# A change to a kernel

A Trainium2 kernel in raw Bass. Each change is traced through the code before it is run; then its result is given, and at the end why.

## The inputs

From the reference program:

~~~python
D_MODEL = 1024
BATCH = 1
SEQ = 512
DEPTH = 1
SSD_EXPAND = 2
D_INNER = SSD_EXPAND * D_MODEL
SSD_HEAD_DIM = 64
SSD_HEADS = D_INNER // SSD_HEAD_DIM
SSD_GROUPS = 8
SSD_STATE = 128
SSD_CONV = 5
SSD_CHUNK = 128
CONV_DIM = D_INNER + 2 * SSD_GROUPS * SSD_STATE
ATTN_HEAD_DIM = 64
ATTN_Q_HEADS = D_MODEL // ATTN_HEAD_DIM
ATTN_KV_HEADS = 4
ATTN_WIDTH = ATTN_Q_HEADS * ATTN_HEAD_DIM
KV_WIDTH = ATTN_KV_HEADS * ATTN_HEAD_DIM
WINDOW = 128
BLOCK = 128
N_BUCKETS = 32
MAX_DISTANCE = 128
D_FF = 4 * D_MODEL
EPS = 1e-6
IN_SPLITS = (D_INNER, CONV_DIM, 2 * SSD_HEADS, ATTN_WIDTH, KV_WIDTH, KV_WIDTH, 2 * D_MODEL)
N_IN = sum(IN_SPLITS)
N_MEM = 256
MIX_WIDTH = D_MODEL
M_HEADS = 4
M_WIDTH = MIX_WIDTH // 2
M_DV = M_WIDTH // M_HEADS
M_DK = M_DV // 2
CONV_K = 4
CHUNK = 64
F_BIAS_LO = 3.0
F_BIAS_HI = 6.0
A_HEADS = 4
A_DV = 128
A_WIDTH = A_HEADS * A_DV
Q_LORA = 256
KV_LORA = 128
NOPE_DIM = 128
ROPE_DIM = 64
A_QK = NOPE_DIM + ROPE_DIM
ROPE_THETA = 10000.0
X_HEADS = 4
def setup_inputs(seed=0):
    out = dict(first_inputs(seed))
    for name, value in second_inputs(seed + 1).items():
        if name != "x":
            out[name + "_2"] = value
    return out
def setup_inputs(seed=0):
    import zlib
    import numpy as np
    out = dict(_drawn_inputs(seed))
    spreads = {}
    factors = {'d_skip': 2.787,
     'attn_sink': 8.0,
     'norm_mix_g_2': 4.614,
     'conv_b_2': 7.895,
     'b_igate_2': 64.0,
     'm_out_g_2': 8.0,
     'cq_norm_g_2': 8.0,
     'ckv_norm_g_2': 6.325,
     'qk_norm_q_2': 8.0,
     'qk_norm_k_2': 8.0,
     'a_out_g_2': 7.409,
     'norm_x_g_2': 8.0,
     'norm_mem_g_2': 8.0,
     'xq_norm_g_2': 8.0,
     'xk_norm_g_2': 8.0,
     'norm_ffn_g_2': 4.51}
    for name, (base, spread) in spreads.items():
        noise = np.random.default_rng([zlib.crc32(name.encode()), seed]).standard_normal(out[name].shape)
        drawn = base * np.exp(spread * noise) if base else spread * noise
        out[name] = __import__('jax').numpy.asarray(drawn.astype(out[name].dtype))
    for name, factor in factors.items():
        out[name] = (out[name] * factor).astype(out[name].dtype)
    return out
~~~

## The kernel

This version passes the check below. Parts that the changes do not touch are left out, as marked.

~~~python
from contextlib import ExitStack
import numpy as np
import concourse.bass as bass
from concourse import mybir
F32 = mybir.dt.float32
F32R = mybir.dt.float32r
I32 = mybir.dt.int32
ALU = mybir.AluOpType
ACT = mybir.ActivationFunctionType
AX = mybir.AxisListType
P = 128
S = 512
T = S // P
D = 1024
DB = D // P
EPS = 1e-6
NEG = -1e30
D_INNER, GROUPS, STATE, HEADS, HD = 2048, 8, 128, 32, 64
R = HEADS // GROUPS
# ... lines 20 to 36 left out
ARENA = 10240
PIECES = 4
def build_program(nc, io, out):
    ctx = ExitStack()
    with ctx:
        def sb(name, shape, dt=F32):
            return ctx.enter_context(nc.sbuf_tensor(name, shape, dt))
        semaphores = {}
        def sem(name):
            if name not in semaphores:
                semaphores[name] = ctx.enter_context(nc.semaphore(name))
            return semaphores[name]
        table = sb("rel_table", [P, 16])
        warm = sb("warm", [P, 1])
        one = sb("one", [P, 1])
        lstat = sb("latent_stats", [P, 64])
        ident = sb("ident", [P, P])
# ... lines 54 to 59 stand in the diff
        h_hi = sb("h_hi", [P, DB, S], F32R)
        h_lo = sb("h_lo", [P, DB, S], F32R)
        with nc.sbuf_tensor("a_free_hi", [P, 16, S], F32) as a_free_hi, nc.sbuf_tensor("a_free_lo", [P, 16, S], F32) as a_free_lo:
            pass
# ... lines 64 to 75 stand in the diff
        mem_dram = nc.dram_tensor("mem_features_saved", [P, DB * N_MEM], F32)
        def A(off, n):
            return arena[:, off:off + n]
# ... lines 79 to 169 left out
        class Linear:
            made = []
# ... lines 172 to 184 left out
        def column_panels(w, c0, n, width=256):
# ... lines 186 to 198 left out
        L_ssd = []
# ... lines 200 to 280 left out
        def dve_link(ins):
            steps["dve"] += 1
            ins.then_inc(dve_steps, 1)
            nc.vector.wait_ge(dve_steps, steps["dve"])
        def counted(semaphore, before):
            return lambda k: (semaphore, before + k + 1)
        def pe_panel(pe, L, i, j0, X, koff=0, ntok=S, only=None, ready=None, ks=None):
# ... lines 288 to 293 left out
            for j, off in enumerate(L.offs):
# ... lines 295 to 297 left out
                bank = banks[(L.b0 + j0 * L.nb + j) % 4]
# ... lines 299 to 310 left out
        def pe_panel_rows(pe, L, i, X, ready, koff=0):
# ... lines 312 to 326 left out
        def pe_panel_with_root(pe, L, i):
            pe_panel(pe, L, i, i, h_x, only=0)
            root_sum_pe(pe)
# ... lines 330 to 336 stand in the diff
            pe.wait_ge(split_ready, L.p0 + i + 1)
            for j in range(T // 2):
                if only is not None and j != only:
                    continue
# ... lines 341 to 346 stand in the diff
                        for n, (a, b) in enumerate(((xh, wh), (xl, wh), (xh, wl))):
                            mm = pe.matmul(banks[blk % 4][:, t * width:(t + 1) * width], a[:, k, tok], b,
                                           start=(k == 0 and n == 0), stop=(k == L.kb - 1 and n == 2))
                mm.then_inc(acc_ready, 1)
        def pe_linear(pe, L, X, koff=0, ntok=S, ready=None):
# ... lines 352 to 360 left out
        def acc(L, b, p0=0, p1=P, n=S):
# ... lines 362 to 364 left out
        def preload(act, func):
# ... lines 366 to 368 left out
            act.activation(warm[:], one[:], func).then_inc(warmed, 1)
        h_x = (h_hi, h_lo)
# ... lines 371 to 374 left out
        def pe_to_features(pe, src, tiles, nb, ring=banks[4:8], ready=None, first=0):
# ... lines 376 to 385 left out
        def act_to_features(act, dst, d0, nb, gain, tiles, ring=banks[4:8], first=0):
# ... lines 387 to 393 left out
        def dve_to_features(dve, dst, d0, nb, gain, tiles, ring=banks[4:8], first=0):
# ... lines 395 to 420 left out
        def dve_row_stats(dve, n, width, per=1):
# ... lines 422 to 428 left out
            dve.tensor_scalar(var[:, 0:n], src, 1.0 / width, EPS, ALU.mult, ALU.add).then_inc(rs_var, 1)
# ... lines 430 to 500 left out
        def unscaled_act(act, gain, ready, dst=h_x, slow=False):
            for b in range(DB):
                act.wait_ge(*ready(b))
                act.activation(dst[0][:, b, :], xT[:, b, :], ACT.Copy, scale=colv(gain, b)).then_inc(nx_hi, 1)
# ... lines 505 to 513 left out
        def unscaled_dve(dve, gain, b, dst=h_x):
            dve.wait_ge(nx_hi, nx_n["hd"] + 1)
            nx_n["hd"] += 1
            dve.scalar_tensor_tensor(dst[1][:, b, :], xT[:, b, :], colv(gain, b), dst[0][:, b, :].bitcast(F32), ALU.mult, ALU.subtract).then_inc(nx_lo, 1)
# ... lines 518 to 521 left out
        def residual_dve(dve, L, dst, gain, beside=None):
# ... lines 523 to 559 left out
        def start_pe(pe):
            pe.wait_ge(x_scaled, T)
            for b in range(DB + 1):
                if b < DB:
                    pe_to_features(pe, XIN, T, b + 1, first=b)
                if b:
                    pe_panel(pe, L_dt, 0, 0, h_x, ready=counted(tp_free, 0), ks=range(b - 1, b))
        def start_act(act):
            preload(act, ACT.Sqrt)
            act_row_stats(act, [(XIN[:, t, :], XSQUARE[:, t, :]) for t in range(T)], T, x_landed)
        def start_scale_act(act):
# ... lines 571 to 576 stand in the diff
            for t in range(2):
                dve.tensor_scalar(XIN[:, t, :], XIN[:, t, :], rstd[:, t:t + 1], None, ALU.mult).then_inc(x_scaled, 1)
            dve.wait_ge(cols_ready, 1)
            dve_to_features(dve, h_x, 0, DB, gain_of("pre_mix"), T)
# ... lines 581 to 600 left out
        def act_evac(act, L, dst):
            for b in range(L.n * L.nb):
                act.wait_ge(acc_ready, L.b0 + b + 1)
                act.activation(dst(b), acc(L, b), ACT.Copy).then_inc(acc_free, 1)
        o = 0
        DTA = A(o, 256); o += 256
        ADT = A(o, 256); o += 256
        OUTD = A(o, 256); o += 256
# ... lines 609 to 615 stand in the diff
        d_c_h = "p (d c h) -> p d c h"
        def dt_stage_pe(pe):
            ssd_block_pe(pe, 0, 0)
# ... lines 619 to 621 left out
            mm.then_inc(dt_pe, 1)
            pe.wait_ge(cols_ready, 2)
            ssd_block_pe(pe, 0, 1)
            ssd_block_pe(pe, 0, 2)
            pe.wait_ge(dt_dve, 3)
            adt = ADT.rearrange(c_h, c=T)
            for n, m in enumerate((m_le[:], m_ge[:], m_gt[:].bitcast(F32), m_lt[:].bitcast(F32))):
# ... lines 629 to 634 stand in the diff
            act.activation(tmps[7][:, 0:64], colv("a_log", 0, 64), ACT.Exp).then_inc(dt_act, 1)
            act.wait_ge(dt_dve, 1)
            act.activation(tmps[2], tmps[1], ACT.Exp).then_inc(dt_act, 1)
            act.wait_ge(dt_dve, 2)
            act.activation(tmps[4], tmps[3], ACT.Ln).then_inc(dt_act, 1)
            act.wait_ge(dt_pe, 2)
            act.activation(OUTD, banks[5][:, 0:256], ACT.Exp).then_inc(dt_act, 1)
            act.activation(STW, banks[5][:, 256:512], ACT.Exp).then_inc(dt_act, 1)
# ... lines 643 to 646 left out
            act.drain().then_inc(dt_act, 1)
# ... lines 648 to 655 left out
        def dt_stage_dve(dve):
            v, nab, e, u, lnu, d1, m, ea = tmps
            dve.wait_ge(cols_ready, 2)
            dve.wait_ge(dt_pe, 1)
            bias = colv("dt_bias", 0, 64).unsqueeze(1).broadcast_to([P, T, 64])
            dve_link(dve.tensor_tensor(v.rearrange(c_h, c=T), banks[4][:, 0:256].rearrange(c_h, c=T), bias, ALU.add))
            dve.scalar_tensor_tensor(nab, v, -1.0, v, ALU.mult, ALU.min).then_inc(dt_dve, 1)
            dve.wait_ge(dt_act, 2)
            dve.tensor_scalar(u, e, 1.0, None, ALU.add).then_inc(dt_dve, 1)
            dve.wait_ge(dt_act, 3)
            dve.wait_ge(dt_dve, 2)
            softplus_tail(dve, e, u, lnu, d1, m, nab)
            dve_link(dve.scalar_tensor_tensor(DTA, v, 0.0, nab, ALU.max, ALU.add))
# ... lines 669 to 678 stand in the diff
            for d in range(2):
                dve.tensor_tensor(stw[:, d], stw[:, d], dtv[:, :, d, :], ALU.mult)
        PB = [A(SSD_O, 3072).rearrange("p (b s) -> p b s", b=6), A(SSD_O + 3072, 3072).rearrange("p (b s) -> p b s", b=6)]
# ... lines 682 to 692 stand in the diff
        XTOK = [last2[0].rearrange(t_f, t=T), xa[:, 0:1024].rearrange(t_f, t=T)]
        ZTOK = [last2[1].rearrange(t_f, t=T), xa[:, 1024:2048].rearrange(t_f, t=T)]
# ... lines 695 to 698 left out
        def both_states(n):
            return HS[:, n:6 - n:5 - 2 * n, :]
# ... lines 701 to 707 stand in the diff
        hp = "p (h f) -> p h f"
        def head(ap, d, c, g):
            return ap.rearrange(d_c_h, d=2, c=T)[:, d, c, g * R:(g + 1) * R]
        def head_c(ap, d, c, g):
            return ap.rearrange(c_h, c=T)[:, c, d * 32 + g * R:d * 32 + (g + 1) * R]
        def over(ap, n):
            return ap.unsqueeze(2).broadcast_to([P, R, n])
        def masked(m):
            return m[:].unsqueeze(1).broadcast_to([P, R, P])
        def ssd_block(L3, b):
            return L3[b // 2], b % 2
        def conv_center_act(act, g, b):
            L, j = ssd_block(L_ssd[g], b)
            cb = conv_column(g, b)
            act.wait_ge(acc_ready, L.b0 + j + 1)
            act.activation(PB[g % 2][:, b, :], acc(L, j), ACT.Identity, scale=colv(f"conv_w{CONV // 2}", cb),
                           bias=colv("conv_b", cb)).then_inc(conv_raw, 1)
        def conv_column(g, b):
            return (16 + g, 24 + g, 2 * g, 2 * g + 1)[b]
        def conv_dve(dve, g, b):
            L, j = ssd_block(L_ssd[g], b)
            src, dst = acc(L, j), PB[g % 2][:, b, :]
            dve.wait_ge(conv_raw, 4 * g + b + 1)
            mid = CONV // 2
            others = [k for k in range(CONV) if k != mid]
            for k in others:
                s = k - mid
                lo, hi = max(0, -s), S - max(0, s)
                ins = dve.scalar_tensor_tensor(dst[:, lo:hi], src[:, lo + s:hi + s], colv(f"conv_w{k}", conv_column(g, b)), dst[:, lo:hi],
                                               ALU.mult, ALU.add)
                if k != others[-1]:
                    dve_link(ins)
            ins.then_inc(acc_free, 1)
        def conv_act(act, g, b):
            L, j = ssd_block(L_ssd[g], b)
            dst = PB[g % 2][:, b, :]
            if b < 4:
                act.wait_ge(acc_free, L.b0 + j + 1)
                act.activation(dst, dst, ACT.Silu).then_inc(conv_done, 1)
# ... lines 747 to 749 left out
        TOK = ((0, 4), (2, 7), (3, 5))
        def tok_pe(pe, g, which):
            for n in which:
                b, bank = TOK[n]
                pe.wait_ge(conv_done, 4 * g + b + 1)
                if g and n < 2:
                    pe.wait_ge(w2_done, 4 * g)
# ... lines 757 to 761 left out
        def tok_act(act, g, which):
            x_ = XTOK[g % 2]
            dsts = (btok, x_[:, :, 0:128], x_[:, :, 128:256])
            for n in which:
                b, bank = TOK[n]
                act.wait_ge(gt_ready, 3 * g + n + 1)
                act.activation(dsts[n], banks[bank][:].rearrange(t_f, t=T), ACT.Copy).then_inc(gt_done, 1)
# ... lines 769 to 783 left out
        def states_pe(pe, g):
            pe.wait_ge(gt_done, 3 * g + 3)
            pe.wait_ge(xw_done, g + 1)
            for n in range(3):
                for d in range(2):
                    mm = pe.matmul(STATE_BANK[n][:, d * 256:(d + 1) * 256], btok[:, chunk_of(d, n), :], state(d, n), start=True, stop=True)
# ... lines 790 to 795 stand in the diff
                    dve.tensor_copy(both_states(0), src).then_inc(st_done, 1)
                    continue
                dve.wait_ge(st_done, 3 * g + n)
                kept = CHD[:, n, :, g * R:(g + 1) * R].unsqueeze(3).broadcast_to([P, 2, R, HD])
# ... lines 800 to 822 stand in the diff
            u = 4 * g + c
            pe.wait_ge(st_done, 3 * g + 3)
# ... lines 825 to 833 left out
            pe.wait_ge(w2_done, u + 1)
            for h in range(R):
# ... lines 836 to 844 stand in the diff
        def chunk_steps_pool(pool, g, c):
# ... lines 846 to 875 stand in the diff
            dve.wait_ge(df_exp, u + 1)
            dve.wait_ge(df_ready, 2 * u + 2)
            cb = banks[7][:, 0:128].unsqueeze(1).broadcast_to([P, R, P])
            dve_link(dve.tensor_tensor(banks[4][:].rearrange(hl, h=R), ex, cb, ALU.mult))
            dve.wait_ge(dm_done, u + 1)
            dve.tensor_tensor(EX, banks[4][:], DM, ALU.mult).then_inc(w2_done, 1)
        def chunk_out_dve(dve, g, c):
# ... lines 883 to 886 left out
            decay = OUTD.rearrange(d_c_h, d=2, c=T)[:, d0:d1, c, g * R:(g + 1) * R].unsqueeze(3).broadcast_to([P, d1 - d0, R, HD])
            dve.wait_ge(y_ready, u + 1)
            dve.wait_ge(acc_free, L_ssd[g][2].b0 + 2)
# ... lines 890 to 926 left out
        def gate_act(act, L, b, dst, c0):
            act.wait_ge(acc_ready, L.b0 + b + 1)
            act.activation(dst, acc(L, b), ACT.Sigmoid, bias=colv("b_gate", c0 + b)).then_inc(acc_free, 1)
        def attn_gate_act(act, b):
# ... lines 931 to 937 stand in the diff
                pe_panel(pe, L_gate_ssd, b // 2, b // 2, h_x, only=b % 2, ks=ks)
                return
            L, j = ssd_block(L_ssd[g], b)
            if b < 4:
                pe_panel(pe, L, 0, 0, h_x, only=j, ks=ks)
            else:
                pe_panel_tokens(pe, L, 0, 0, h_x, only=j)
# ... lines 945 to 966 stand in the diff
            pe.wait_ge(y_done, 4 * GROUPS)
            gnorm_pe(pe, GROUPS - 1)
            pe_panel(pe, L_ssd_out, 0, 0, a_x, ks=range(0, 2 * GROUPS - 2))
        HIGH_BY_ACT = list(range(L_ssd[1][1].p0, L_gate_ssd.p0)) + [L_attn[1][0].p0, L_attn[1][1].p0] + [L_mlp[0][0][0].p0 + 1, L_u.p0 + 1] + [L.p0 for L in (L_va, L_low, L_vb, *L_gate_m)] + [L_out2.p0 + 2, L_out2.p0 + 3] + list(range(L_kx.p0, L_vx.p0 + 2))
        high_by_act, low_by_dve = sem("high_by_act"), sem("low_by_dve")
        LOW_SHARED = [L_attn[1][0].p0, L_out2.p0 + 2]
        def split_low_dve(dve, panel):
            slot, half = panel % 2, slice(DB * P, DB * 2 * P)
            dve.wait_ge(high_by_act, HIGH_BY_ACT.index(panel) + 1)
            dve.tensor_tensor(w_lo[:, slot, half], raw[:, slot, half], w_hi[:, slot, half].bitcast(F32), ALU.subtract).then_inc(low_by_dve, 1)
        def split_high_act(act, L, i=0):
# ... lines 978 to 980 left out
            act.activation(w_hi[:, slot, 0:size], raw[:, slot, 0:size], ACT.Copy).then_inc(high_by_act, 1)
# ... lines 982 to 987 stand in the diff
            conv_act(act, 0, 4)
            for g in range(GROUPS):
                conv_act(act, g, 5)
                tok_act(act, g, (0, 1))
# ... lines 992 to 1000 stand in the diff
                        split_high_act(act, L_ssd[g + 1][2])
                    if g + 2 < GROUPS and c == 2:
                        split_high_act(act, L_ssd[g + 2][0])
                    if g and c == 0:
                        act_to_features(act, a_x, 2 * g - 2, 2, gnorm_gain(g - 1), T, GN_RING)
# ... lines 1006 to 1014 stand in the diff
                        preload(act, ACT.Exp)
            gate_act(act, L_gate_ssd, 5, SSD_GATE[5], 0)
            preload(act, ACT.Sqrt)
            gnorm_act(act, GROUPS - 1)
            for b in range(6, DB):
                gate_act(act, L_gate_ssd, b, SSD_GATE[b], 0)
            act_to_features(act, a_x, 2 * GROUPS - 2, 2, gnorm_gain(GROUPS - 1), T, GN_RING)
# ... lines 1022 to 1031 stand in the diff
                    if g and c == 0:
                        dve_to_features(dve, a_x, 2 * g - 2, 2, gnorm_gain(g - 1), T, GN_RING)
# ... lines 1034 to 1039 stand in the diff
        YS = A(0, 4096).rearrange("p (b s) -> p b s", b=8)
        mixed = sem("mixed")
# ... lines 1042 to 1091 left out
        def attn_pe(pe, units, mem, hooks=None):
            n0 = at_base["pe"]
            at_base["pe"] += len(units)
            def scores(u):
                n = n0 + u
                if n >= 2:
                    pe.wait_ge(at_m, n - 1)
                w = units[u]
                if "q_ready" in w:
                    pe.wait_ge(*w["q_ready"])
                for i, (qT, kT) in enumerate(w["q"]):
                    mm = pe.matmul(score_bank[n % 2][:, 0:w["n"]], qT, kT, start=(i == 0), stop=(i == len(w["q"]) - 1))
                mm.then_inc(at_s, 1)
# ... lines 1105 to 1195 left out
        br_ready, br_done = sem("br_ready"), sem("br_done")
# ... lines 1197 to 1200 left out
        def bias_act(act):
            act.wait_ge(br_ready, 1)
            act.activation(bias_row[0:16, :], banks[7][0:16, :], ACT.Copy, scale=8.0).then_inc(br_done, 1)
            act.wait_ge(br_done, 1)
# ... lines 1205 to 1221 left out
        def window_units():
            units = []
            for g in range(KV_HEADS):
                for r in range(REP):
                    h = g * REP + r
                    for n in range(T):
                        k0, k1 = max(0, n - 1) * P, min(T, n + 2) * P
                        j0 = k0 - (n - 1) * P
# ... lines 1230 to 1267 left out
        def window_q_act(act, g, b):
            L = L_attn[g][0]
            act.wait_ge(acc_ready, L.b0 + b + 1)
            for i, rows in enumerate(HALVES):
                act.activation(QS[g % 2][rows, 2 * b + i, :], acc(L, b)[rows], ACT.Copy).then_inc(wq_hi, 1)
# ... lines 1273 to 1374 left out
        def mix_act(act):
            for b in range(DB):
                act.wait_ge(mixed, b + 1)
                act.activation(a_hi[:, 8 + b, :], YS[:, b, :], ACT.Copy).then_inc(mix_hi, 1)
            act.wait_ge(mix_lo, DB)
            act.dma_start(XAGAIN, x_in).then_inc(x_loaded, 16)
            for i, gains in enumerate((io["qk_norm_q_2"], io["qk_norm_k_2"])):
                act.dma_start(m_ge[:, i * ROPE:(i + 1) * ROPE], gains[0, NOPE:A_QK].partition_broadcast(P)).then_inc(gains_loaded, 16)
# ... lines 1383 to 1391 left out
        def mix_dve(dve):
            def low(b):
                dve.wait_ge(mix_hi, b + 1)
                dve.tensor_tensor(a_lo[:, 8 + b, :], YS[:, b, :], a_hi[:, 8 + b, :].bitcast(F32), ALU.subtract).then_inc(mix_lo, 1)
# ... lines 1396 to 1428 left out
        def mlp_act(act, k):
            for half in range(2):
                L1, L2 = L_mlp[k][half]
                def high(b):
                    act.wait_ge(acc_free, L1.b0 + b + 1)
                    act.activation(a_hi[:, b, :], SQR[b % 2], ACT.Copy).then_inc(ml_hi, 1)
# ... lines 1435 to 1453 left out
        def mlp_dve(dve, k):
            for half in range(2):
                L1, L2 = L_mlp[k][half]
                n0 = 32 * k + 16 * half
                def low(b):
                    dve.wait_ge(ml_hi, n0 + b + 1)
                    dve.tensor_tensor(a_lo[:, b, :], SQR[b % 2], a_hi[:, b, :].bitcast(F32), ALU.subtract).then_inc(ml_lo, 1)
# ... lines 1461 to 1483 left out
        def split_act(act, src, d, n=S):
            sp_n["act"] += 1
            act.activation(a_hi[:, d, 0:n], src, ACT.Copy).then_inc(sp_hi, 1)
        def split_dve(dve, src, d, n=S):
            sp_n["dve"] += 1
            dve.wait_ge(sp_hi, sp_n["dve"])
            dve.tensor_tensor(a_lo[:, d, 0:n], src, a_hi[:, d, 0:n].bitcast(F32), ALU.subtract).then_inc(sp_lo, 1)
# ... lines 1491 to 1494 left out
        RING = [A(2048, 512), A(2560, 512)]
# ... lines 1496 to 1503 left out
        CONV_IN = [a_free_hi[:, b, :] for b in (13, 14, 5, 6)]
# ... lines 1505 to 1530 left out
        QN, KN = a_free_hi[:, 4:8, :], a_free_lo[:, 4:8, :]
# ... lines 1532 to 1536 left out
        ml = {k: sem("ms_" + k) for k in ("gates", "rows", "rows_in", "conv", "uc", "qk", "act", "dve", "pe", "arg", "exp", "w", "num", "out", "sq", "inverse", "padded", "bc", "head", "ss", "root")}
# ... lines 1538 to 1561 left out
        def rope_tables_act(act):
            act.wait_ge(lt["ang"], 1)
            k, c = A(2176, 128), A(2304, 128)
            for dst, src, sign in ((SINM, k, -1.0), (SINP, k, 1.0), (COS, c, 1.0)):
                act.activation(dst.rearrange("p t f -> p (t f)"), src, ACT.Sin, scale=sign).then_inc(lt["sin"], 1)
# ... lines 1567 to 1584 left out
        def conv_dve2(dve):
# ... lines 1586 to 1588 left out
            for b in range(5):
                if b < 4:
                    dst, src = RING[b % 2], CONV_IN[b]
# ... lines 1592 to 1629 left out
        def gate_rows_dve(dve):
# ... lines 1631 to 1633 left out
            zero = cmask[0:4, 0:1].broadcast_to([4, S])
# ... lines 1635 to 1646 left out
        def tokens_act(act, L, i, dst, func=ACT.Copy, width=None, only=None):
            width = width or L.w
# ... lines 1649 to 1690 left out
        def q_block_act(act, i):
            t, j = i // 2, i % 2
            bank = acc(L_uq, i, 0, P, 384)
# ... lines 1694 to 1744 left out
        def turn_pe(pe, f):
# ... lines 1746 to 1749 left out
            bank = turned_bank(f)
# ... lines 1751 to 1763 left out
        def turned_act(act, f):
            act.wait_ge(lt["turn"], f + 1)
            bank = turned_bank(f)
# ... lines 1767 to 1769 left out
            else:
                dst, gain, t = (QN, "qn", f) if f < 4 else (KN, "kn", f - 6)
# ... lines 1772 to 1784 left out
        def mlstm_pe(pe):
# ... lines 1786 to 1821 left out
            mm.then_inc(ml["rows"], 1)
# ... lines 1823 to 1857 left out
        def mlstm_num_pe(pe, h, part=range(T)):
# ... lines 1859 to 1869 left out
        def mlstm_bc_pe(pe, h):
# ... lines 1871 to 1874 left out
            pe.matmul(BC[h % 2][:], ident[:, h:h + 1].broadcast_to([P, P]), DECAY_ROWS, start=True, stop=True).then_inc(ml["bc"], 1)
        def mlstm_arg_dve(dve, h):
            dve.wait_ge(ml["bc"], h + 1)
            blocks = "p (t f) -> p t f"
            dve.tensor_tensor(MDIAG[h % 2].rearrange(blocks, t=T), BC[h % 2][:].rearrange(blocks, t=T),
                              MMASK.unsqueeze(1).broadcast_to([P, T, P]), ALU.add).then_inc(ml["arg"], 1)
# ... lines 1881 to 1890 left out
        def mlstm_act(act):
# ... lines 1892 to 1930 left out
            act.wait_ge(ml["rows"], 1)
# ... lines 1932 to 2022 left out
        def latent_units():
            units = []
            for h in range(A_HEADS):
                rows = slice(64 * (h % 2), 64 * (h % 2) + 64)
# ... lines 2027 to 2087 left out
        def heads_query_pool(pool):
# ... lines 2089 to 2091 left out
            for h in range(M_HEADS):
                rows = (m_lt[:, 64:65], m_gt[:, 63:64])[h % 2].bitcast(F32)
                pool.tensor_tensor(Q_PADDED[:, h, :], QM[:, h // 2, :], rows.broadcast_to([P, S]), ALU.mult).then_inc(ml["padded"], 1)
        def memory_pool(pool):
# ... lines 2096 to 2099 left out
            for k in parts:
                pool.tensor_tensor(h_hi[:, k, 0:N_MEM], memory[:, k], one[:].unsqueeze(2).broadcast_to([P, 2, N_MEM]), ALU.mult).then_inc(mem_hi, 1)
# ... lines 2102 to 2175 left out
        def key_act(act, i):
            bank = acc(L_kx, i)
            act.wait_ge(acc_ready, L_kx.b0 + i + 1)
            act.activation(XKT[:, :, i * 256:(i + 1) * 256], bank.rearrange("p (t f) -> p t f", t=X_TILES), ACT.Copy)
            act.activation(K_SQ[i], bank, ACT.Square).then_inc(acc_free, 1)
# ... lines 2181 to 2235 left out
        def cross_dve(dve):
            residual_dve(dve, L_out2, a_upper_x, "norm_x", lambda d: split_low_dve(d, L_out2.p0 + 2))
            t_h_f = "p t (h f) -> p t h f"
            for i in range(2):
                dve.wait_ge(acc_free, L_kx.b0 + i + 1)
                dve.tensor_reduce(lstat[:, 4 * i:4 * i + 4], K_SQ[i].rearrange("p (n f) -> p n f", f=X_HD), AX.X, ALU.add).then_inc(xk_red, 1)
# ... lines 2242 to 2247 left out
            for i in range(2):
                for b in (2 * i, 2 * i + 1):
                    dve.wait_ge(acc_free, L_qx.b0 + b + 1)
                    dve.tensor_reduce(lstat[:, 8 + 4 * b:12 + 4 * b], Q_SQ[b].rearrange("p (n f) -> p n f", f=X_HD), AX.X, ALU.add).then_inc(xq_red, 1)
# ... lines 2252 to 2269 left out
        def _(sp):
            cols_sync(sp, first_cols, first_cols_loaded)
            for L in Linear.made:
# ... lines 2273 to 2275 left out
                def load(i, j0):
# ... lines 2277 to 2280 left out
                    dst = raw[:, slot, 0:L.kb * L.w].rearrange("p (k n) -> p k n", k=L.kb)
                    if L.pieces:
                        for at, k, width, c, n, src in L.pieces:
                            part = raw[:, slot, at:at + k * width].rearrange("p (k n) -> p k n", k=k)[:, :, c:c + n]
                            sp.dma_start(part, src).then_inc(raw_landed[slot], 16)
                    elif L.parts == 1:
                        sp.dma_start(dst, L.src(i)).then_inc(raw_landed[slot], 16)
                    else:
                        for half, src in enumerate(L.src(i)):
                            n = L.w // 2
                            sp.dma_start(dst[:, :, half * n:(half + 1) * n], src).then_inc(raw_landed[slot], 16)
# ... lines 2292 to 2299 left out
        def _(pool):
# ... lines 2301 to 2309 left out
            pool.affine_select(out=cmask[:, 384:512], in_=cmask[:, 384:512], compare_op=ALU.is_ge, fill=NEG, base=0,
                               pattern=[[-1, P]], channel_multiplier=1).then_inc(const_made, 1)
            pool.wait_ge(const_made, N_CONST - 2)
            for m, src in ((m_gt, GT), (m_lt, LT)):
# ... lines 2314 to 2321 stand in the diff
                for n, first in enumerate((L_mlp[0][0][0], L_u)):
                    if panel == first.p0 + 2:
                        post_pool(pool, n)
                if panel == L_if.p0:
                    rope_gains_pool(pool)
            def split(idx, slot, size, landed, free):
# ... lines 2328 to 2337 left out
                for k in range(0 if by_act else PIECES):
                    part = slice(k * n, (k + 1) * n)
                    pool.tensor_tensor(w_hi[:, slot, part], raw[:, slot, part], one[:].broadcast_to([P, n]), ALU.mult).then_inc(split_hi, 1)
                shared = isinstance(idx, int) and idx in LOW_SHARED
                for k in range(PIECES // 2 if shared else PIECES):
                    part = slice(k * n, (k + 1) * n)
# ... lines 2344 to 2400 left out
            finish_act(act)
# ... lines 2402 to 2407 stand in the diff
            ssd_stage_dve(dve)
# ... lines 2409 to 2459 left out
    return {"onehot": onehot, "rope_inv": (np.float32(1.0) / np.float32(10000.0) ** step).astype(np.float32)}
# ... lines 2461 to 2467 stand in the diff
        arrays[f"in_{name}"] = a
        io[name] = nc.dram_tensor(f"in_{name}", a.shape, mybir.dt.from_np(a.dtype), kind="ExternalInput").ap()
    out = nc.dram_tensor("out_x", (1, S, D), F32, kind="ExternalOutput").ap()
# ... lines 2471 to 2473 left out
~~~

## The check

Each version is built for the chip and then run in the instruction-level simulator with its race detector on. The run must end, and the outputs must be finite and agree with the reference within bounds. A version can fail by a data race, a semaphore race, a deadlock, NaN or inf, wrong values, a read of memory that it has not written, or a refusal by the build. The simulator fills memory that was never written with NaN and refuses most reads of bytes that still belong to an earlier tile.

## Change 1, to the kernel above

~~~diff
--- before.py
+++ after.py
@@ -54,6 +54,7 @@
         m_le = sb("m_le", [P, P])
         m_ge = sb("m_ge", [P, P])
         cmask = sb("cmask", [P, S])
+        pick = sb("pick", [P, 44])
         raw = sb("w_raw", [P, 2, 2048])
         w_hi = sb("w_hi", [P, 2, 2048], F32R)
         w_lo = sb("w_lo", [P, 2, 2048], F32R)
@@ -64,12 +65,15 @@
         a_hi = sb("a_hi", [P, 16, S], F32R)
         a_lo = sb("a_lo", [P, 16, S], F32R)
         xT = sb("x_features", [P, DB, S])
+        with nc.sbuf_tensor("arena_rounded", [P, ARENA], F32R) as arena_rounded:
+            pass
         arena = sb("arena", [P, ARENA])
         banks = [ctx.enter_context(nc.psum_tensor(f"bank{i}", [P, 512], F32)) for i in range(8)]
         m_gt = sb("m_gt", [P, P], F32R)
         m_lt = sb("m_lt", [P, P], F32R)
         cols = sb("cols", [P, 624])
         small = sb("small", [P, 128])
+        moving = sb("decay_moving", [P, 2 * T - 1, S], F32R)
         ones = one[:].broadcast_to([P, P])
         bias_row_dram = nc.dram_tensor("bias_row", [16, 512], F32)
         bias_dram = nc.dram_tensor("bias_rows", [P + 1, 16, 512], F32)
@@ -330,7 +334,7 @@
             pe_panel(pe, L, i, i, h_x, only=1, ks=range(0, 4))
             root_row_pe(pe)
             pe_panel(pe, L, i, i, h_x, only=1, ks=range(4, DB))
-        def pe_panel_tokens(pe, L, i, j0, X, only=None, width=None):
+        def pe_panel_tokens(pe, L, i, j0, X, only=None, width=None, between=None):
             xh, xl = X
             slot = (L.p0 + j0) % 2
             width = width or L.w
@@ -341,6 +345,8 @@
                 blk = L.b0 + i * L.nb + j
                 pe.wait_ge(acc_free, blk - 3)
                 for t in range(2):
+                    if t and between:
+                        between()
                     tok = slice((2 * j + t) * P, (2 * j + t + 1) * P)
                     for k in range(L.kb):
                         wh, wl = (w[:, slot, k * width:(k + 1) * width] for w in (w_hi, w_lo))
@@ -571,6 +577,12 @@
             act.wait_ge(x_rstd, 1)
             for t in range(2, T):
                 act.activation(XIN[:, t, :], XIN[:, t, :], ACT.Copy, scale=rstd[:, t:t + 1]).then_inc(x_scaled, 1)
+        PICK_J, PICK_G, PICK_RG = pick[:, 0:R], pick[:, R:R + GROUPS], pick[:, 12:44]
+        pick_made = sem("pick_made")
+        def picks_dve(dve):
+            dve.tensor_reduce(PICK_J, ident[:].rearrange("p (m j) -> p j m", j=R), AX.X, ALU.add)
+            dve_link(dve.tensor_reduce(PICK_RG, ident[:].rearrange("p (m j) -> p m j", j=R), AX.X, ALU.add))
+            dve.tensor_reduce(PICK_G, PICK_RG.rearrange("p (r g) -> p g r", g=GROUPS), AX.X, ALU.add).then_inc(pick_made, 1)
         def start_dve(dve):
             dve_row_stats(dve, T, D)
             dve.drain().then_inc(x_rstd, 1)
@@ -609,7 +621,8 @@
         STW = A(o, 256); o += 256
         CHD = A(o, 256).rearrange("p (n d h) -> p n d h", n=T, d=2); o += 256
         SSD_O = o
-        adt_split, dt_dve, dt_act, dt_pe = sem("adt_split"), sem("dt_dve"), sem("dt_act"), sem("dt_pe")
+        dt_dve, dt_act, dt_pe = sem("dt_dve"), sem("dt_act"), sem("dt_pe")
+        cs_ready, cs_hi, cs_lo = sem("cs_ready"), sem("cs_hi"), sem("cs_lo")
         dtT = A(SSD_O, 512)
         tmps = [A(SSD_O + 512 + 256 * i, 256) for i in range(8)]
         c_h = "p (c h) -> p c h"
@@ -629,6 +642,12 @@
                 d = n % 2
                 pe.matmul(banks[5][:, n * 128:(n + 1) * 128], m, adt[:, :, d * 32:d * 32 + 32], start=True, stop=True)
             pe.matmul(banks[6][:, 0:256], ones[:], ADT, start=True, stop=True).then_inc(dt_pe, 1)
+            pe.wait_ge(br_done, 1)
+            for d, m in enumerate((m_le, m_ge)):
+                pe.wait_ge(adt_rows, d + 1)
+                for c in range(T):
+                    mm = pe.matmul(CS_BANK[d][:, c * P:(c + 1) * P], ADT_ROWS[d][:, c * P:(c + 1) * P], m[:], start=True, stop=True)
+                mm.then_inc(cs_ready, 1)
         def dt_stage_act(act):
             act.wait_ge(acc_ready, L_dt.b0 + 1)
             act.activation(dtT[0:64, :], acc(L_dt, 0, 0, 64), ACT.Copy).then_inc(acc_free, 1)
@@ -669,10 +688,9 @@
             ab = ea[:, 0:64].unsqueeze(1).broadcast_to([P, T, 64])
             dve.scalar_tensor_tensor(ADT.rearrange(c_h, c=T), DTA.rearrange(c_h, c=T), -1.0, ab, ALU.mult, ALU.mult).then_inc(dt_dve, 1)
             dve.wait_ge(dt_dve, 3)
-            rounded = a_hi[:, 10, 0:256]
-            dve_link(dve.tensor_copy(rounded, ADT))
-            dve.tensor_copy(ADT_HI, rounded.bitcast(F32))
-            dve.tensor_tensor(ADT_LO, ADT, rounded.bitcast(F32), ALU.subtract).then_inc(adt_split, 2)
+            for d in range(2):
+                rows = ADT.rearrange(c_h, c=T)[:, :, d * 32:d * 32 + 32].unsqueeze(2).broadcast_to([P, T, 4, 32])
+                dve.tensor_copy(ADT_ROWS[d].rearrange("p (c r h) -> p c r h", c=T, r=4), rows).then_inc(adt_rows, 1)
             dve.wait_ge(dt_act, 5)
             dtv = DTA.rearrange("p (c d h) -> p c d h", c=T, d=2)
             stw = STW.rearrange(d_c_h, d=2, c=T)
@@ -682,11 +700,43 @@
         o = SSD_O + 6144
         RF, RB, EX, DM = (A(o + 512 * i, 512) for i in range(4))
         o += 2048
-        ADT_HI, ADT_LO, ADT_BOTH = A(o, 256), A(o + 256, 256), A(o, 512); o += 512
-        DECAYS = [[t[:, b + i, :] for t in (a_hi, a_lo) for b in (10, 12)] for i in range(2)]
-        FAST = GROUPS - 2
-        def masks_made(u):
-            return 4 * min(u + 1, FAST * T) + 2 * max(0, u + 1 - FAST * T)
+        RB_AT = o - 3 * 512
+        BACK = A(o, 512); o += 512
+        ADT_ROWS, adt_rows = [PB[1][:, d, :] for d in range(2)], sem("adt_rows")
+        CS_BANK = (banks[4], banks[7])
+        CS_T, CS_S = [a_lo[:, 12 + d, :] for d in range(2)], [a_hi[:, 12 + d, :] for d in range(2)]
+        STILL = [[arena_rounded[:, SSD_O + 3072 * i + (4 + d) * 512:SSD_O + 3072 * i + (5 + d) * 512] for d in range(2)] for i in range(2)]
+        mv_made, st_made, cs_set, dm_back, dm_min = sem("mv_made"), sem("st_made"), sem("cs_set"), sem("dm_back"), sem("dm_min")
+        def moving_of(c, d):
+            n = 2 * c + d
+            return moving[:, n, :] if n < 2 * T - 1 else arena_rounded[:, RB_AT:RB_AT + 512]
+        def sums_set_pool(pool):
+            pool.memset(a_lo[:, 12:14, :], -1.0).then_inc(cs_set, 1)
+            pool.memset(a_hi[:, 12:14, :], 1.0).then_inc(cs_set, 1)
+        def sums_high_act(act):
+            act.wait_ge(cs_set, 2)
+            for d in range(2):
+                act.wait_ge(cs_ready, d + 1)
+                act.activation(CS_T[d][0:64], CS_BANK[d][0:64], ACT.Copy)
+                act.activation(CS_S[d][64:128], CS_BANK[d][64:128], ACT.Copy).then_inc(cs_hi, 1)
+        def sums_low_dve(dve):
+            for d in range(2):
+                dve.wait_ge(cs_hi, d + 1)
+                for part, rows in ((CS_T[d], slice(32, 64)), (CS_S[d], slice(96, 128))):
+                    ins = dve.tensor_tensor(part[rows], CS_BANK[d][rows], part[rows].bitcast(F32), ALU.subtract)
+                ins.then_inc(cs_lo, 1)
+        def moving_pool(pool, g, c):
+            for d in range(2):
+                sums = CS_T[d].bitcast(F32)[:, c * P:(c + 1) * P].unsqueeze(1).broadcast_to([P, R, P])
+                pool.tensor_tensor(moving_of(c, d).rearrange("p (h l) -> p h l", h=R), sums, over(PICK_J, P), ALU.mult).then_inc(mv_made, 1)
+        def still_pool(pool, g, c):
+            if g == 0:
+                pool.wait_ge(pick_made, 1)
+                pool.wait_ge(cs_lo, 2)
+            if g >= 2:
+                pool.wait_ge(df_ready, 8 * (g - 2) + 7)
+            for d in range(2):
+                pool.tensor_tensor(STILL[g % 2][d], CS_S[d].bitcast(F32), PICK_G[:, g:g + 1].broadcast_to([P, S]), ALU.mult).then_inc(st_made, 1)
         assert o <= ARENA, o
         t_f = "p (t f) -> p t f"
         last2 = [t[:, 14:16, :].rearrange("p b s -> p (b s)") for t in (a_free_hi, a_free_lo)]
@@ -701,7 +751,7 @@
         conv_raw, conv_done = sem("conv_raw"), sem("conv_done")
         st_ready, st_done, xw_done = sem("st_ready"), sem("st_done"), sem("xw_done")
         gt_ready, gt_done = sem("gt_ready"), sem("gt_done")
-        df_ready, df_exp, w2_done, r_done = sem("df_ready"), sem("df_exp"), sem("w2_done"), sem("r_done")
+        df_ready, df_exp, w2_done = sem("df_ready"), sem("df_exp"), sem("w2_done")
         dm_part, dm_done = sem("dm_part"), sem("dm_done")
         y_ready, y_done = sem("y_ready"), sem("y_done")
         hl = "p (h l) -> p h l"
@@ -790,6 +840,8 @@
                 mm.then_inc(st_ready, 1)
         def states_dve(dve, g):
             for n in range(3):
+                if n == 2:
+                    chunk_least_dve(dve, g, 0)
                 dve.wait_ge(st_ready, 3 * g + n + 1)
                 src = STATE_BANK[n][:].rearrange("p (d f) -> p d f", d=2)
                 if n == 0:
@@ -800,23 +852,22 @@
                 d_h_f = "p d (h f) -> p d h f"
                 dve_link(dve.tensor_tensor(both_states(n).rearrange(d_h_f, h=R), both_states(n - 1).rearrange(d_h_f, h=R), kept, ALU.mult))
                 dve.tensor_tensor(both_states(n), both_states(n), src, ALU.add).then_inc(st_done, 1)
-        def chunk_scores_pe(pe, g, c):
+        def chunk_decay_pe(pe, g, c):
             u = 4 * g + c
-            pe.wait_ge(r_done, masks_made(u))
+            pe.wait_ge(st_made, 2 * g + 2)
+            if g == 0:
+                pe.wait_ge(mv_made, 2 * c + 2)
             if c == 0:
                 pe.wait_ge(gt_done, 3 * g + 3)
+                pe.wait_ge(st_done, 3 * g + 1)
             else:
                 pe.wait_ge(w2_done, u)
-            if g < FAST:
-                pairs = [(m[:], DECAYS[u % 2][2 * d + i]) for d, m in enumerate((m_gt, m_lt)) for i in range(2)]
-            else:
-                pairs = [(m_gt[:].bitcast(F32), RF), (m_lt[:].bitcast(F32), RB)]
-            for i, (m, decay) in enumerate(pairs):
-                mm = pe.matmul(banks[4][:], m, decay, start=(i == 0), stop=(i == len(pairs) - 1))
+            for d, bank in enumerate((banks[4], banks[7])):
+                mm = pe.matmul(bank[:], STILL[g % 2][d][:, c * P:(c + 1) * P], moving_of(c, d), start=True, stop=True)
             mm.then_inc(df_ready, 1)
-            if c == 0:
-                pe.wait_ge(st_done, 3 * g + 1)
+        def chunk_scores_pe(pe, g, c):
             sl = slice(c * P, (c + 1) * P)
+            pe.wait_ge(dm_back, 4 * g + c + 1)
             pe.wait_ge(conv_done, 4 * g + 2)
             pe.matmul(banks[7][:, 0:128], PB[g % 2][:, 0, sl], PB[g % 2][:, 1, sl], start=True, stop=True).then_inc(df_ready, 1)
         def chunk_out_pe(pe, g, c):
@@ -836,9 +887,13 @@
                 mm = pe.matmul(banks[5][:, h * HD:(h + 1) * HD], EX.rearrange(hl, h=R)[:, h, :], XTOK[g % 2][:, c, h * HD:(h + 1) * HD],
                                start=True, stop=True)
             mm.then_inc(y_ready, 1)
+        def chunk_back_act(act, g, c):
+            u = 4 * g + c
+            act.wait_ge(df_ready, 2 * u + 1)
+            act.activation(BACK, banks[7][:], ACT.Copy).then_inc(dm_back, 1)
         def chunk_act(act, g, c):
             u = 4 * g + c
-            act.wait_ge(df_ready, 2 * u + 1)
+            act.wait_ge(dm_min, u + 1)
             if u >= 1:
                 act.wait_ge(y_ready, u)
             act.activation(EX, banks[4][:], ACT.Exp).then_inc(df_exp, 1)
@@ -846,30 +901,23 @@
             u = 4 * g + c
             if u >= 1:
                 pool.wait_ge(w2_done, u)
-            forward, backward = DM, RF if g < FAST else ADT_BOTH
+            forward, backward = DM, RF
             for dst, m, d in ((forward, m_le, 0), (backward, m_ge, 1)):
                 pool.tensor_tensor(dst.rearrange(hl, h=R), masked(m), over(head_c(DTA, d, c, g), P), ALU.mult).then_inc(dm_part, 1)
             pool.wait_ge(dm_part, 2 * u + 2)
             pool.tensor_tensor(DM, forward, backward, ALU.add).then_inc(dm_done, 1)
-        def chunk_masks_pool(pool, g, c):
-            u = 4 * g + c
-            before = u - (2 if g < FAST else 1)
-            if before >= 0:
-                pool.wait_ge(df_ready, 2 * before + 1)
-            if u == 0:
-                pool.wait_ge(adt_split, 2)
-            if u == FAST * T:
-                pool.wait_ge(dm_done, u)
-            for d, m in enumerate((m_le, m_ge)):
-                made = ((DECAYS[u % 2][2 * d], ADT_HI), (DECAYS[u % 2][2 * d + 1], ADT_LO)) if g < FAST else (((RF, RB)[d], ADT),)
-                for dst, src in made:
-                    pool.tensor_tensor(dst.rearrange(hl, h=R), masked(m), over(head_c(src, d, c, g), P), ALU.mult).then_inc(r_done, 1)
-        masks_before = {}
+        sums_before = {L_ssd[0][2].p0: [(sums_set_pool,)]}
         for g in range(GROUPS):
             p = L_ssd[g][2].p0
-            for k, make, c in ((2, chunk_masks_pool, 0), (3, chunk_steps_pool, 0), (3, chunk_masks_pool, 1), (4, chunk_steps_pool, 1),
-                               (4, chunk_masks_pool, 2), (4, chunk_steps_pool, 2), (4, chunk_masks_pool, 3), (5, chunk_steps_pool, 3)):
-                masks_before.setdefault(p + k, []).append((make, g, c))
+            for k, make, c in ((2, still_pool, 0), (3, chunk_steps_pool, 0), (4, chunk_steps_pool, 1), (4, chunk_steps_pool, 2), (5, chunk_steps_pool, 3)):
+                sums_before.setdefault(p + k, []).append((make, g, c))
+            if g == 0:
+                for c, k in enumerate((2, 3, 4, 4)):
+                    sums_before[p + k].append((moving_pool, g, c))
+        def chunk_least_dve(dve, g, c):
+            u = 4 * g + c
+            dve.wait_ge(dm_back, u + 1)
+            dve.tensor_tensor(banks[4][:], banks[4][:], BACK, ALU.min).then_inc(dm_min, 1)
         def chunk_weights_dve(dve, g, c):
             u = 4 * g + c
             ex = EX.rearrange(hl, h=R)
@@ -931,7 +979,7 @@
             gate_act(act, L_gate_attn[b], 0, ATTN_GATE[b], DB + b)
         START_BLOCKS = (0, 1)
         PE_BLOCKS = ((2,), (3,), (4,), (5,))
-        CONV_BLOCKS = ((0,), (1,), (2,), (3,))
+        CONV_BLOCKS = ((), (1,), (2,), (3,))
         SILU_BLOCKS = ((0,), (1,), (2,), (3, 4))
         def ssd_block_pe(pe, g, b, ks=None):
             if g == GROUPS:
@@ -945,22 +993,29 @@
         def ssd_stage_pe(pe):
             for b in range(3, 6):
                 ssd_block_pe(pe, 0, b)
+            pe.wait_ge(cs_lo, 2)
             for g in range(GROUPS):
                 tok_pe(pe, g, (0, 1))
                 ssd_block_pe(pe, g + 1, START_BLOCKS[0])
                 tok_pe(pe, g, (2,))
                 ssd_block_pe(pe, g + 1, START_BLOCKS[1])
                 states_pe(pe, g)
+                chunk_decay_pe(pe, g, 0)
                 for c in range(T):
-                    chunk_scores_pe(pe, g, c)
                     for b in PE_BLOCKS[c]:
+                        scores = lambda g=g, c=c: chunk_scores_pe(pe, g, c)
+                        if b >= 4 and g + 1 < GROUPS:
+                            L, j = ssd_block(L_ssd[g + 1], b)
+                            pe_panel_tokens(pe, L, 0, 0, h_x, only=j, between=scores)
+                            continue
+                        ssd_block_pe(pe, g + 1, b, range(0, 4))
+                        scores()
                         if g and c == 0:
-                            ssd_block_pe(pe, g + 1, b, range(0, 3))
                             pe.wait_ge(st_done, 3 * g + 3)
                             gnorm_pe(pe, g - 1)
-                            ssd_block_pe(pe, g + 1, b, range(3, DB))
-                        else:
-                            ssd_block_pe(pe, g + 1, b)
+                        ssd_block_pe(pe, g + 1, b, range(4, DB))
+                    if c + 1 < T:
+                        chunk_decay_pe(pe, g, c + 1)
                     chunk_out_pe(pe, g, c)
             for b in range(6, DB):
                 ssd_block_pe(pe, GROUPS, b)
@@ -982,6 +1037,8 @@
         def ssd_stage_act(act):
             for b in range(4):
                 conv_center_act(act, 0, b)
+                if b == 1:
+                    sums_high_act(act)
                 if b:
                     conv_act(act, 0, b - 1)
             conv_act(act, 0, 3)
@@ -992,9 +1049,12 @@
                 if g + 1 < GROUPS:
                     split_high_act(act, L_ssd[g + 1][1])
                 tok_act(act, g, (2,))
+                if g + 1 < GROUPS:
+                    conv_center_act(act, g + 1, 0)
                 preload(act, ACT.Sqrt if g else ACT.Exp)
                 if g:
                     gnorm_act(act, g - 1)
+                chunk_back_act(act, g, 0)
                 for c in range(T):
                     chunk_act(act, g, c)
                     if g + 1 < GROUPS and c == 0:
@@ -1006,9 +1066,13 @@
                     if g + 1 < GROUPS:
                         for b in CONV_BLOCKS[c]:
                             conv_center_act(act, g + 1, b)
+                        if c + 1 < T:
+                            chunk_back_act(act, g, c + 1)
                         for b in SILU_BLOCKS[c]:
                             conv_act(act, g + 1, b)
                     else:
+                        if c + 1 < T:
+                            chunk_back_act(act, g, c + 1)
                         for b in SILU_BLOCKS[c]:
                             gate_act(act, L_gate_ssd, b, SSD_GATE[b], 0)
                     if c + 1 < T:
@@ -1022,10 +1086,14 @@
         def ssd_stage_dve(dve):
             for b in range(4):
                 conv_dve(dve, 0, b)
+                if b == 1:
+                    sums_low_dve(dve)
             for g in range(GROUPS):
                 state_inputs_dve(dve, g)
                 if g:
                     gnorm_dve(dve, g - 1)
+                if g + 1 < GROUPS:
+                    conv_dve(dve, g + 1, 0)
                 states_dve(dve, g)
                 for c in range(T):
                     chunk_weights_dve(dve, g, c)
@@ -1034,6 +1102,8 @@
                     if g + 1 < GROUPS:
                         for b in CONV_BLOCKS[c]:
                             conv_dve(dve, g + 1, b)
+                    if c + 1 < T:
+                        chunk_least_dve(dve, g, c + 1)
                     chunk_out_dve(dve, g, c)
             gnorm_dve(dve, GROUPS - 1)
             dve_to_features(dve, a_x, 2 * GROUPS - 2, 2, gnorm_gain(GROUPS - 1), T, GN_RING)
@@ -2314,8 +2384,8 @@
                 pool.tensor_tensor(m[:], src, one[:].broadcast_to([P, P]), ALU.mult).then_inc(const_made, 1)
             pool.wait_ge(const_made, N_CONST)
             def beside(panel):
-                for make, g, c in masks_before.get(panel, ()):
-                    make(pool, g, c)
+                for make, *at in sums_before.get(panel, ()):
+                    make(pool, *at)
                 if panel == L_out2.p0:
                     heads_query_pool(pool)
                     memory_pool(pool)
@@ -2402,6 +2472,7 @@
         @block.vector
         def _(dve):
             dve.wait_ge(const_made, N_CONST)
+            picks_dve(dve)
             start_dve(dve)
             dt_stage_dve(dve)
             stage_end(dve, "dve")
@@ -2461,7 +2532,7 @@
 def kernel(**inputs):
     import concourse.bacc as bacc
     from concourse.bass_utils import run_bass_kernel_spmd
-    nc = bacc.Bacc("TRN2", target_bir_lowering=False, num_devices=1)
+    nc = bacc.Bacc("TRN2", target_bir_lowering=False, num_devices=1, dynamic_dma_scratch_size=1024)
     arrays, io = {}, {}
     for name, a in {**inputs, **constants()}.items():
         a = np.ascontiguousarray(a)
~~~

### Trace

1. Hunks in order.
- `pick` [P,44] F32 and `moving` [P,7,512] F32R are new. `arena_rounded` is a released F32R view allocated just before `arena`.
- `pe_panel_tokens` gains `between`.
- `picks_dve` is new and increments `pick_made`.
- `adt_split` goes. `cs_ready`, `cs_hi`, `cs_lo` come, with eight matmuls into `banks[4]` and `banks[7]`.
- ADT_HI/LO and DECAYS become ADT_ROWS, BACK, CS_T, CS_S and STILL.
- `chunk_masks_pool` and `r_done` go. `still_pool`, `moving_pool`, `chunk_back_act` and `chunk_least_dve` come.
- PE, ACT and DVE stage orders change, and block 0 of group g+1 moves before the chunks.
- The DMA scratch size becomes 1024.

2. Space. `moving` is 7·512·4 = 14336 B and `pick` 176 B, together 14512 B. The Trainium skill's page "SBUF — State Buffer" gives a 16 KiB DMA-descriptor reserve; 16384−1024 = 15360 B is released, so net use falls by 848 B. Whether any DMA is issued on the Pool queue and needs a larger ring is in left-out lines. `arena_rounded` and `arena` have equal size and start at the same free point, so they alias.

3. Does the algebra hold? ADT_ROWS is laid out (c r h) with r=4, h=32, so 512 columns. `lhsT` = a chunk's 128 columns and `rhs` = `m_le` give row p = 32r+h holding the inclusive prefix sum of head h. `m_ge` gives the suffix sum. CS_T rows 0–31 hold high, 32–63 low, 64–127 hold −1. CS_S rows 0–63 hold 1, 64–95 high, 96–127 low. The product summed over p is cs(l)−cs(s).

4. Selection. PICK_J[p,j] is 1 for p%4=j. PICK_RG[p,m] is 1 for p//4=m. PICK_G sums over r, so it is 1 for (p//4)%8=g, that is (p%32)//4=g. Together they pick head 4g+j once in each of the four row groups. Columns 0:4, 4:12, 12:44 do not overlap. PICK_RG is linked with a wait before PICK_G reads it.

5. Is `min` the former sum of two decays? ADT is −dt·exp(a), never positive. For l>s the forward difference is ≤0 and the backward one ≥0; for l<s the reverse; for l=s both are 0, since the same high and low parts cancel. The old `m_gt`·`m_le` pair sums s<t<=l, the same interval. Values agree up to the rounding of the low part.

6. First use of banks 4 and 7. PE has waited `dt_dve` 3, after DVE read v from `banks[4]`. For `banks[7]` it waits `br_done` 1, which follows `bias_act`'s read. Where the bias matmul and `bias_act` are issued is left out; if they came after this wait, it would hang, but no printed line shows that. DVE increments `adt_rows` without waiting on PE's new part.

7. Partition operands: ACT writes 0:64 and 64:128; DVE writes 32:64 and 96:128 with both inputs on the same rows, one PSUM input each. ACT is on bank 7 for d=1 while DVE reads bank 4 after `cs_hi` 1, so no collision. PE waits `cs_lo` 2 before `tok_pe` writes banks 4 and 7.

8. `sums_high_act` needs `cs_set` 2. Pool does this beside `L_ssd[0][2].p0`, which needs only older panels consumed by blocks 0 to 2. ACT has already issued center block 1, so DVE's `conv_dve` for block 1 can precede `sums_low_dve`. PE block 5 needs `acc_free` for dt, b0 and b1 only. No circle appears. The memset writes F32R data; the Trainium skill does not say whether that dtype is refused there.

9. Address overlaps. tmps end at SSD_O+2560; ADT_ROWS lie at 3072–4096. STILL[0] at 2048–3072 overlaps tmps 6 and 7, but the pool waits `cs_lo` 2, after ADT was formed from `ea`. STILL[1] is 5120–6144. RB_AT = SSD_O+6656 = RB, which `chunk_steps_pool` does not use: its forward is DM and its backward RF. Another user of PB blocks 4 and 5 would be in left-out lines; visible convolutions store only b<4 there.

10. CS_S in a_hi 12, 13: features for d0=12 are written at g=7, c=0, after `chunk_act(7,0)` and `chunk_weights_dve(7,0)`. That chain goes back through `dm_min`, `dm_back`, `df_ready` to PE's `st_made` 16, the last read of CS_S. After `cs_lo` 2, CS_T is read only by `moving_pool` in group 0.

11. Pool order for g=0. p+2: still, moving 0. p+3: steps 0, moving 1. p+4: steps 1, steps 2, moving 2, moving 3. Can steps 2 block moving 2? Steps 2 waits `w2_done` 2, from `chunk_weights_dve(0,1)`, which needs steps 1 and scores 1. Scores 1 is issued inside block 3, before decay 2. Decay 2 itself waits `w2_done` 2, so the order is consistent. Pool reaches p+4 after splitting panel p+3, which needs panel p+1 freed by blocks 0 and 1, and those precede decay 2 on PE. Decay 3 finds `mv_made` 8 from p+4 without block 5.

12. STILL reuse: for g=2 the pool waits `df_ready` 7, the decay of (0,3) (2·3+1). For g=7 it waits 47 = 2·23+1, chunk (5,3). Correct at both ends.

13. Chunk loop, u=0: decay gives `df_ready` 1; ACT copies bank 7 to BACK (`dm_back` 1); DVE takes min into bank 4 (`dm_min` 1); ACT exponentiates; PE scores wait `dm_back` 1, giving `df_ready` 2. For u=13, decay waits `w2_done` 13, so DVE has finished reading both banks. At c=0 `gt_done` and `st_done` 3g+1 cover them, and `tok_pe` has waited `w2_done` 4g. For u=31, ACT waits `df_ready` 63 and DVE `df_ready` 64. BACK is rewritten only after `chunk_act(u-1)` waited `dm_min` u. The min has one PSUM input.

14. Does DVE in `states_dve` with n=2 stall? It waits `dm_back`; ACT reaches it after center block 0 and `gnorm_act`, whose DVE part was issued earlier. PE's decay needs `st_done` 3g+1, met at n=0. `chunk_least_dve(c+1)` precedes `chunk_out_dve(c)`, and PE's decay c+1 likewise precedes its output; none waits for `y_done` of c in printed lines.

15. Early center block 0 writes PB[(g+1)%2][:,0]. Its last reader is PE's scores (g−1,3), before `tok_pe(g)`. ACT has waited `gt_ready` of group g, and the Trainium skill's page "TensorE: Matmul & The Clock Gate" states that MATMULs complete in program order. For g=0 the buffer is ADT_ROWS, released by `cs_ready` 2. `conv_raw` order stays 0,1,2,3. Block 5 of g is freed by ACT before it, so `acc_free` keeps block order. Block 4 at c=2 needs b0 freed and block 5 at c=3 needs b1 freed; both are earlier.

16. `between` runs once, at t=1, after the first half's group closed; it writes bank 7, not the accumulator bank. For the last group, b 4 and 5 use the `ks` path, split 0–3 and 4–7, covering all eight.

17. Weighing: no printed line fails. Remaining doubts are the `br_done` position, hidden users of PB blocks 4 and 5, the F32R memset and the smaller scratch. The riskiest new access is the shared `banks[7]`, closed by `pe.wait_ge(dm_back, 4 * g + c + 1)` and `pe.wait_ge(w2_done, u)`. The forecast is a pass.

Verdict before the run: it passes the check (chance of passing: 76 in 100).

### Result

The version was refused by the build.

~~~text
AssertionError: memset: ap has dtype dt.float32r, which MEMSET cannot write (the compiler back end fails NEFF generation with NCC_IXCG864, an ISA check); memset a float32 bitcast of the access pattern instead, ap.bitcast(dt.float32), which fills it with the constant's float32 bits (a float32r matmul truncates the low 12 mantissa bits of whatever the tile holds)
  line 2424, in split_panel: split(idx, idx % 2, size, landed_at(idx), last_block(idx - 2) if idx >= 2 else None)
  line 2399, in split: beside(idx)
  line 2388, in beside: make(pool, *at)
  line 714, in sums_set_pool: pool.memset(a_lo[:, 12:14, :], -1.0).then_inc(cs_set, 1)
~~~

## Trying a fix

Step 8 left open whether a `memset` of F32R data is refused; the message answers that it is. `a_hi` and `a_lo` are declared F32R, and `sums_set_pool`, added by the change, passes `a_lo[:, 12:14, :]` to `pool.memset` at line 714. Lines 2424, 2399 and 2388 are only the calls that lead there while the kernel is built. The next line does the same with `a_hi[:, 12:14, :]`, which the build had not reached. A repair can supply float32 views of the same bytes at both places. The constants -1.0 and 1.0 have no low mantissa bits to lose, and the Pool products read both tiles as F32 anyway. No other printed line passes F32R data to a `memset`.

~~~diff
--- before.py
+++ after.py
@@ -712,6 +712,6 @@
             return moving[:, n, :] if n < 2 * T - 1 else arena_rounded[:, RB_AT:RB_AT + 512]
         def sums_set_pool(pool):
-            pool.memset(a_lo[:, 12:14, :], -1.0).then_inc(cs_set, 1)
-            pool.memset(a_hi[:, 12:14, :], 1.0).then_inc(cs_set, 1)
+            pool.memset(a_lo[:, 12:14, :].bitcast(F32), -1.0).then_inc(cs_set, 1)
+            pool.memset(a_hi[:, 12:14, :].bitcast(F32), 1.0).then_inc(cs_set, 1)
         def sums_high_act(act):
             act.wait_ge(cs_set, 2)
~~~

Both fills now have a float32 output over the same bytes, as the message asks, so the refusal should go. Addresses, the two increments of `cs_set` and the SBUF total stay as they were. The build stopped before any simulation, so a later fault may still be hidden: the place of `br_done` in PE's order, the smaller DMA scratch, or a race over banks 4 and 7. The printed waits cover the banks, so a pass is more likely than not. Chance of passing: 77 in 100.

The patched version passed the check.

The run confirms that float32 views at both fills clear the refusal and that the check then passes. The patched version was not run on a chip. The patch cures the fault: the output that MEMSET cannot write is gone, and the same constants reach the same bytes. It gives up no overlap and no part of the change.

## Why change 1 failed

The rule that decides the case comes from the message: a memset's output may not have dtype float32r. It concerns the access pattern's dtype, not the value written or how the tile is used later. Before the change no printed line filled an F32R tile by memset: Pool's products wrote `DECAYS` in `a_hi` and `a_lo`.

On a chip. The build refuses this version, so no program exists and nothing reaches a chip.

The trace in hindsight. Step 8 reached the exact place but left the operand's legality open. Step 17 listed it again as a doubt and still forecast a pass, ranking `banks[7]` as the riskier access. Its "no printed line fails" was wrong for the two memsets.

The printed code gave a hint, though not the rule itself. Wherever else it shows Pool filling an F32R tile, as with `m_gt`, `m_lt`, `w_hi` and `h_hi`, it uses `pool.tensor_tensor`: with a multiplication by `one` for these tiles, and by the mask for `DECAYS`. These two memsets were therefore a new combination of instruction and output dtype and deserved the largest share of the doubt.

The recounted figures hold, with the new scratch size taken as bytes per partition: 14512 B added, 15360 B released, 848 B net, and STILL[1] at SSD_O+5120. Steps 3 to 7 and 9 to 16 concern execution, which the failing version never reached. The patched version did reach it and passed, and its only difference from the failing version is the dtype view of the two fills.

To carry over. When a change adds a memset, check the dtype of the access pattern it writes: by the message, a float32r one is refused. The cure here was to memset a float32 bitcast of the same bytes, which leaves the tile F32R for its other users.
